# A change to a kernel

A Trainium2 kernel in Tile. Each change is traced through the code before it is run; then its result is given, and at the end why.

## The inputs

From the reference program:

~~~python
D_MODEL = 1024
BATCH = 1
SEQ = 512
DEPTH = 2
N_MIXERS = 2
N_GDN_LAYERS = (DEPTH + N_MIXERS - 1) // N_MIXERS
N_MLA_LAYERS = DEPTH // N_MIXERS
GDN_HEADS = 8
GDN_HEAD_DIM = 128
GDN_KEY_DIM = GDN_HEADS * GDN_HEAD_DIM
GDN_VALUE_DIM = GDN_HEADS * GDN_HEAD_DIM
GDN_CONV = 4
GDN_CHUNK = 64
GDN_IN = 2 * GDN_KEY_DIM + 2 * GDN_VALUE_DIM + 2 * GDN_HEADS
MLA_HEADS = 8
MLA_NOPE = 128
MLA_ROPE = 64
MLA_V = 128
MLA_Q_RANK = 384
MLA_KV_RANK = 256
MLA_IN = MLA_Q_RANK + MLA_KV_RANK + MLA_ROPE
ROPE_THETA = 10000.0
Q_BLOCK = 128
D_FF = ((8 * D_MODEL + 3 * 256 - 1) // (3 * 256)) * 256
N_MOD = 6
EPS = 1e-6
DEPTH_2 = 1
RET_HEADS = 4
RET_QK_DIM = 128
RET_V_DIM = 256
RET_CHUNK = 128
ATTN_Q_HEADS = 16
ATTN_KV_HEADS = 2
ATTN_HEAD_DIM = 64
WINDOW = 128
ATTN_BLOCK = 128
D_FF_2 = -(-8 * D_MODEL // (3 * 256)) * 256
RET_QK = RET_HEADS * RET_QK_DIM
RET_V = RET_HEADS * RET_V_DIM
ATTN_Q = ATTN_Q_HEADS * ATTN_HEAD_DIM
ATTN_KV = ATTN_KV_HEADS * ATTN_HEAD_DIM
def setup_inputs(seed=0):
    out = dict(first_inputs(seed))
    for name, value in second_inputs(seed + 1).items():
        if name != "x":
            out[name + "_2"] = value
    return out
def setup_inputs(seed=0):
    import zlib
    import numpy as np
    out = dict(_drawn_inputs(seed))
    spreads = {}
    factors = {'gdn_norm_g': 3.941,
     'mla_q_norm_g': 8.0,
     'mla_kv_norm_g': 7.739,
     'ln1_g_2': 3.765,
     'b_in_2': 2.796,
     'ret_norm_g_2': 8.0,
     'attn_sinks_2': 64.0,
     'ln2_g_2': 12.15,
     'lnf_g_2': 7.718}
    for name, (base, spread) in spreads.items():
        noise = np.random.default_rng([zlib.crc32(name.encode()), seed]).standard_normal(out[name].shape)
        drawn = base * np.exp(spread * noise) if base else spread * noise
        out[name] = __import__('jax').numpy.asarray(drawn.astype(out[name].dtype))
    for name, factor in factors.items():
        out[name] = (out[name] * factor).astype(out[name].dtype)
    return out
~~~

## The kernel

This version passes the check below. Parts that the changes do not touch are left out, as marked.

~~~python
import itertools
import math
from contextlib import ExitStack, nullcontext
import numpy as np
import concourse.bacc as bacc
import concourse.bass as bass
import concourse.tile as tile
from concourse import mybir
from concourse.bass_utils import run_bass_kernel_spmd
F32 = mybir.dt.float32
F32R = mybir.dt.float32r
I32 = mybir.dt.int32
# ... lines 13 to 16 left out
P = 128
T = 512
D = 1024
KD = 8
NC4 = 4
DFF = 2816
FGROUPS = ((0, 8), (8, 15), (15, 22))
EPS = 1e-6
NEG = -1e30
H1 = 8
def shape_constants():
    f32 = np.float32
    i = np.arange(P)
    c = {}
# ... lines 31 to 37 stand in the diff
    sq.append(np.where(i[None, :] > i[:, None], 0.0, NEG))
    c["c_sq"] = np.ascontiguousarray(np.stack(sq, 1).astype(f32))
    inv = (10000.0 ** (-np.arange(0, 64, 2) / 64)).astype(f32)
    cols = np.zeros((P, 2), f32)
    cols[:, 0] = inv[i % 32]
    cols[:, 1] = np.where((i // 32) % 2 == 0, -1.0, 1.0)
    c["c_col"] = cols
# ... lines 45 to 74 left out
def laid_out(inputs):
    a = {name: np.asarray(x) for name, x in inputs.items()}
    out = {name: a[name] for name in PLAIN}
    out["xT"] = a["x"][0].T.reshape(KD, P, T).transpose(1, 0, 2)
# ... lines 79 to 86 left out
    uq = a["mla_w_uq"].reshape(1, 384, H1, 192)
# ... lines 88 to 92 left out
class Weight:
    def __init__(self, ap, lo=0, hi=None):
        self.ap, self.lo, self.hi = ap, lo, ap.shape[2] if hi is None else hi
# ... lines 96 to 105 left out
HALF = (slice(0, T // 2), slice(T // 2, T))
def mm3(nc, ps, whi, wlo, hhi, hlo, first, last):
    nc.tensor.matmul(ps, whi, hhi, start=first, stop=False)
    nc.tensor.matmul(ps, whi, hlo, start=False, stop=False)
    nc.tensor.matmul(ps, wlo, hhi, start=False, stop=last)
class Loom:
    def __init__(self):
        self.t = 0.0
    def run(self, chains, filler, side=None, every=4):
        at = {g: self.t for g in chains}
        count, tries = 0, 0
        while at:
            ready = [g for g in at if at[g] <= self.t]
            for g in ready:
# ... lines 120 to 122 left out
                if r is END:
# ... lines 124 to 127 left out
            if ready:
                continue
            c = next(filler, END)
            if c is END or c is None:
# ... lines 132 to 134 left out
            else:
                self.t += c
                count, tries = count + 1, 0
                if side is not None and count % every == 0:
# ... lines 139 to 142 left out
def v4(a):
    return a.rearrange("p (c t) -> p c t", c=NC4)
def b4(a):
    return a.rearrange("p (c o) -> p c o", o=1).broadcast_to([P, NC4, P])
CS = [slice(c * P, (c + 1) * P) for c in range(NC4)]
class Norm:
    late = False
    def __init__(self, net, gain, shift=None, pre=None, fresh=None):
        self.net, self.gain, self.shift, self.pre = net, gain, shift, pre
        self.scales = [1.0] if pre is None else [1.0, pre]
# ... lines 153 to 155 left out
    def add(self, n, half=None):
        net, nc = self.net, self.net.nc
        cols = slice(0, T) if half is None else HALF[half]
        x = net.xT[n][:, cols]
        for i, s in enumerate(self.scales):
            sc = s if isinstance(s, float) else s[:, n:n + 1]
            if n == 0:
                nc.scalar.activation(self.acc[i][:, cols], x, AF.Square, scale=sc)
                continue
            sq = net.nm.tile([P, T], F32, name="sq", bufs=3)[:, cols]
            nc.scalar.activation(sq, x, AF.Square, scale=sc)
            if n == KD - 1:
                self.last[i] = sq
            else:
                (nc.gpsimd if half is None else nc.vector).tensor_tensor(self.acc[i][:, cols], self.acc[i][:, cols], sq, op=ALU.add)
    def sums(self, half):
        net, nc = self.net, self.net.nc
        ps = net.s("ssps")
        for i in range(len(self.scales)):
            for c in range(2):
                cs = CS[2 * half + c]
                o = ps[:, 2 * i + c:2 * i + c + 1]
                nc.tensor.matmul(o, self.acc[i][:, cs], net.ones[:, 0:1], start=True, stop=False)
                nc.tensor.matmul(o, self.last[i][:, CS[c]], net.ones[:, 0:1], start=False, stop=True)
        return ps
    def steps(self, half):
# ... lines 182 to 184 left out
        ps = self.sums(half)
# ... lines 186 to 188 left out
        for k in range(KD):
# ... lines 190 to 194 left out
            x = net.xT[k][:, cols]
            t = net.nm.tile([P, T // 2], F32, name="nt", bufs=4)
# ... lines 197 to 231 left out
    def add(self, n, half=None):
# ... lines 233 to 240 left out
        nc.scalar.activation(hi, x, AF.Copy, scale=g)
# ... lines 242 to 245 left out
        ps = self.sums(half)
# ... lines 247 to 255 left out
class Net:
    def __init__(self, tc, I, es):
        self.tc, self.nc, self.I, self.es = tc, tc.nc, I, es
        self.cst = self.pool("cst", 1, es)
        self.sm = self.pool("sm", 4, es)
        self.adp = self.pool("adp", 1, es)
        self.hp = self.pool("hp", 8, es)
        self.xp = self.pool("xp", KD, es)
        self.pp = self.pool("pp", 3, es, space=PSUM)
        self.sp = self.pool("sp", 5, es, space=PSUM)
        self.wide, self.turn, self.lopool, self.quick, self.behind = False, 0, False, False, None
        es.enter_context(tc.manual_schedule(engines={mybir.EngineType.PE}))
    def pool(self, name, bufs, es, **k):
        if k.get("space") is None:
            k["reuse_waits"] = "tile"
        return es.enter_context(self.tc.tile_pool(name=name, bufs=bufs, **k))
# ... lines 272 to 274 left out
    def first(self, gen, offset=300):
# ... lines 276 to 282 left out
        return self.xp.tile([P, T], F32, name=name, tag="x")
    def ps(self, name="ps"):
# ... lines 285 to 289 left out
    def s(self, name="sps"):
        self.turn += 1
        if self.wide and self.turn % 8 < 3:
            return self.bank(name)
        return self.sp.tile([P, T], F32, name=name, tag="sp")
    def constants(self):
        nc, I, cst = self.nc, self.I, self.cst
        self.ones = cst.tile([P, P + 232], F32, name="ones")[:, 0:P]
        nc.vector.memset(self.ones, 1.0)
        self.sq = cst.tile([P, 3, P], F32, name="c_sq")
        self.ident, self.triu, self.mneg_up = (self.sq[:, i, :] for i in range(3))
        col = cst.tile([P, 2], F32, name="c_col")
        nc.scalar.dma_start(col, I["c_col"])
        self.invf, self.ropesign = col[:, 0:1], col[:, 1:2]
    def W(self, name, layer=0):
        return Weight(self.I[name][layer])
    def start(self, pool, small, ab, specs):
        nc, I, sm = self.nc, self.I, self.sm
        xs, xt = [], []
        for k in range(0, KD, 2):
            xt.append(pool.tile([P, 2, T], F32, name="xt", bufs=4))
            nc.sync.dma_start(xt[-1], I["xT"][:, k:k + 2, :])
            xs.extend(xt[-1][:, i, :] for i in range(2))
        vec = self.cst.tile([P, NCOL], F32, name="columns")
        self.crow = self.cst.tile([P, D], F32, name="crow")
        nc.sync.dma_start(self.sq[:, 0, :], I["c_sq"][:, 0, :])
        nc.sync.dma_start(self.crow, I["c"].broadcast_to([P, D]))
        nc.sync.dma_start(vec, I["columns"])
        self.v, at = {}, 0
        for key, _, n in COLUMNS:
            self.v[key] = vec[:, at:at + n]
            at += n
        self.adab, self.bin = self.v["adab"], self.v["bin"]
        with self.tc.high_priority(offset=1000):
            acc = pool.tile([P, 2, T], F32, name="xacc")
            for k in range(NC4):
                sq = acc if k == 0 else pool.tile([P, 2, T], F32, name="xsq", bufs=3)
                if k < NC4 - 1:
                    nc.scalar.activation(sq, xt[k], AF.Square)
                else:
                    nc.vector.tensor_tensor(sq[:, 0, :], xt[k][:, 0, :], xt[k][:, 0, :], op=ALU.mult)
                    nc.scalar.activation(sq[:, 1, :], xt[k][:, 1, :], AF.Square)
# ... lines 332 to 338 left out
            for c in range(NC4):
                for i, x in enumerate((acc, sq)):
                    nc.tensor.matmul(sums[:, c:c + 1], x[:, 0, CS[c]], self.ones[:, 0:1], start=i == 0, stop=i == 1)
# ... lines 342 to 345 left out
            for c in range(NC4):
                if c % 2:
                    lasta = nc.scalar.activation(dg[:, c, :], self.ident, AF.Copy, scale=rs[:, c:c + 1])
# ... lines 349 to 353 left out
            nc.scalar.copy(row, ps)
        self.mod = self.cst.tile([P, 2, 6, KD], F32, name="mod")
        nc.scalar.activation(self.crow, self.crow, AF.Silu)
        self.dt = self.cst.tile([P, 2, H1], F32, name="dtb")
        nc.scalar.dma_start(self.dt[:, 0, :], I["gdn_dt_bias"].broadcast_to([P, H1]))
        nc.scalar.dma_start(self.dt[:, 1, :], I["gdn_a_log"].broadcast_to([P, H1]))
        self.na = self.cst.tile([P, H1], F32, name="na")
# ... lines 361 to 365 left out
        raw = self.cst.tile([P, 2, KD], F32, name="modraw")
# ... lines 367 to 370 left out
        def load(k):
            ws.append([pool.tile([P, D], F32, name="adaw", bufs=8) for _ in range(2)])
            for v, t in enumerate(ws[-1]):
                nc.sync.dma_start(t, I["ada_w"][0, 8 * v + k])
        def reduce(k):
            for v, t in enumerate(ws[k]):
                nc.vector.tensor_tensor_reduce(t, t, self.crow, 1.0, 0.0, ALU.mult, ALU.add, raw[:, v, k:k + 1])
        def columns(k):
            nc.vector.tensor_tensor(self.mod[:, 0, 0:2, k], raw[:, :, k], self.adab[:, 0:16].rearrange("p (v k) -> p v k", v=2)[:, :, k], op=ALU.add)
# ... lines 380 to 382 left out
        def upper(k):
# ... lines 384 to 386 left out
            nc.scalar.activation(hi, xs[k], AF.Identity, scale=g[:, k:k + 1], bias=self.mod[:, 0, 0, k:k + 1])
            nc.scalar.activation(xs[k], xs[k], AF.Identity, scale=g[:, k:k + 1], bias=self.mod[:, 0, 0, k:k + 1])
# ... lines 389 to 426 left out
        nc.scalar.dma_start(self.sq[:, 1:3, :], I["c_sq"][:, 1:3, :])
        nc.vector.tensor_scalar(self.convh, self.convh, 0.5, None, op0=ALU.mult)
        return h, pss[0], pss[1:]
    def rsqrt(self, x, n, out=None, name="rs"):
        nc, sm = self.nc, self.sm
        y = out if out is not None else sm.tile([P, n], F32, name=name + "y")
# ... lines 433 to 439 left out
    def ada(self, layer, vecs):
        nc = self.nc
        while self.behind is None:
            yield
        for v in vecs:
            raw = self.sm.tile([P, KD], F32, name="adaraw", bufs=2)
            for k in range(KD):
                wt = self.adp.tile([P, D], F32, name="adaw", bufs=2)
                nc.sync.dma_start(wt, self.I["ada_w"][layer, 8 * v + k])
                yield
                with self.tc.issue_after(self.behind):
                    nc.vector.tensor_tensor_reduce(wt, wt, self.crow, 1.0, 0.0, ALU.mult, ALU.add, raw[:, k:k + 1])
            o = (layer * 6 + v) * KD
            nc.vector.tensor_tensor(self.mod[:, layer, v, :], raw, self.adab[:, o:o + KD], op=ALU.add)
# ... lines 454 to 459 stand in the diff
        assert kc * n <= 1024
        raw = self.wr.tile([P, kc, n], F32, name="wraw", tag="wraw", align_bytes=self.align)
        at = 0
        for w in ws:
            nc.sync.dma_start(raw[:, :, at:at + w.shape[2]], w)
            at += w.shape[2]
        if self.align is None:
            hi, lo = (self.wp.tile([P, 1088], F32R, name=x, tag=x)[:, self.off:self.off + kc * n].rearrange("p (k n) -> p k n", k=kc) for x in ("whi", "wlo"))
        else:
            hi, lo = (self.wp.tile([P, kc, n], F32R, name=x, tag=x) for x in ("whi", "wlo"))
# ... lines 470 to 476 stand in the diff
        step = 1024 // n
        a, out = 0, ([], [])
        for m in range(-(-w.kn // step)):
            b = a + -(-(w.kn - a) // (-(-w.kn // step) - m))
            hi, lo = self.panel(w.tiles(a, b, c, n))
            out[0].extend(hi[:, i, :] for i in range(b - a))
            out[1].extend(lo[:, i, :] for i in range(b - a))
            a = b
        return out
    def proj(self, ps, wt, h, cols=slice(0, T), ks=None):
        n = len(wt[0])
        for k in range(n) if ks is None else ks:
# ... lines 489 to 515 left out
    def add_to_x(self, n, ps, gate, cols=slice(0, T)):
        x = self.xT[n][:, cols]
        if gate is None:
# ... lines 519 to 521 left out
    def residual(self, w, h, gate, norm, firsts=(), side=lambda: None, pre=None, nh=4):
        pre, wt, fw = pre or {}, {}, []
        loom, done, ready = Loom(), {}, {}
# ... lines 525 to 527 left out
        def get(n):
# ... lines 529 to 531 left out
            elif KD <= n < KD + len(firsts) and len(fw) == n - KD:
                fw.append(firsts[n - KD]())
            self.lopool, self.off = False, 0
        def products():
# ... lines 536 to 549 left out
            for half, cols in enumerate(HALF):
# ... lines 551 to 558 left out
                done[half] = loom.t + (3 if half else 1.2)
                if norm.late:
                    ready[half] = loom.t + 1.8
# ... lines 562 to 564 left out
            for half, cols in enumerate(HALF):
                while ready.get(half, 1e9) > loom.t:
# ... lines 567 to 571 left out
        def statistics(half):
            while done.get(half, 1e9) > loom.t:
                yield 0, 0.3
            yield from norm.steps(half)
            ready.setdefault(half, loom.t + 1.5)
        f = products()
        loom.run([self.first(statistics(0)), self.first(statistics(1))], f)
        loom.t += 10
# ... lines 580 to 584 left out
        ps = self.s(name)
        return [ps[:, 0:256], ps[:, 256:512]]
    def tr4(self, src):
        ps = self.s("trps")
        for cs in CS:
            self.nc.tensor.transpose(ps[:, cs], src[:, cs], self.ident)
        return ps
    def gdn_gates(self, pool, ps):
        nc, I = self.nc, self.I
        abT = self.g_gh("abT")[0:16, :]
        nc.vector.tensor_copy(abT, ps[0:16, :])
        ps = self.s("abps2")
        for c in range(NC4):
            nc.tensor.transpose(ps[:, 16 * c:16 * c + 16], abT[:, CS[c]], self.ident[:16, :16])
# ... lines 599 to 601 left out
        tl = lambda name: pool.tile([P, NC4, H1], F32, name=name)
        bc = lambda a: a.rearrange("p (o h) -> p o h", o=1).broadcast_to([P, NC4, H1])
# ... lines 604 to 618 left out
        nc.scalar.activation(beta, ab[:, :, 8:16], AF.Exp, scale=-1.0)
# ... lines 620 to 623 left out
        ps = self.s("gcps")
# ... lines 625 to 627 left out
        th = lambda name: pool.tile([P, H1, NC4], F32, name=name)
# ... lines 629 to 637 left out
    def gdn_conv(self, t1, ps, ch):
        nc = self.nc
        y, z = t1("cy"), t1("cz")
        if self.quick:
            ps, raw = t1("craw"), ps
            nc.scalar.copy(ps, raw)
        w = lambda i: self.convh[:, i, ch:ch + 1]
        nc.scalar.activation(y, ps, AF.Copy, scale=w(3))
        if ch >= 16:
            for i in (2, 1, 0):
                nc.vector.scalar_tensor_tensor(y[:, 3 - i:T], ps[:, 0:T - 3 + i], w(i), y[:, 3 - i:T], op0=ALU.mult, op1=ALU.add)
        else:
            nc.scalar.activation(z[:, 1:T], ps[:, 0:T - 1], AF.Copy, scale=w(2))
            nc.gpsimd.memset(z[:, 0:1], 0.0)
            nc.vector.scalar_tensor_tensor(y[:, 2:T], ps[:, 0:T - 2], w(1), y[:, 2:T], op0=ALU.mult, op1=ALU.add)
            nc.vector.scalar_tensor_tensor(z[:, 3:T], ps[:, 0:T - 3], w(0), z[:, 3:T], op0=ALU.mult, op1=ALU.add)
            nc.gpsimd.tensor_tensor(y, y, z, op=ALU.add)
        nc.scalar.activation(z, y, AF.Tanh)
        nc.vector.scalar_tensor_tensor(y, z, 1.0, y, op0=ALU.add, op1=ALU.mult)
        return y
    def gdn_keys(self, h, hl, q, k, lp, st):
# ... lines 659 to 661 left out
        for c in range(NC4):
            nc.tensor.matmul(rps[:, CS[c]], self.g_g[:, c, h:h + 1].broadcast_to([P, P]), self.triu, start=True, stop=True)
        dm = self.g_gh("at")
        nc.vector.tensor_tensor(v4(dm), v4(rps), self.mneg_up.rearrange("p (o t) -> p o t", o=1).broadcast_to([P, NC4, P]), op=ALU.add)
        st.qd = self.g_gh("qd")
        nc.scalar.activation(st.qd, rps, AF.Exp)
        for c, cs in enumerate(CS):
# ... lines 669 to 671 left out
        kps = self.tr4(k)
        ss = sm.tile([P, 2, NC4], F32, name="gss")
        junk = self.g_hd.tile([P, 2, T], mybir.dt.bfloat16, name="junk", tag="junk", bufs=1)
        for c, cs in enumerate(CS):
            nc.scalar.activation(junk[:, 0, cs], kps[:, cs], AF.Square, accum_out=ss[:, 0, c:c + 1])
        st.kraw = self.g_gh("kraw")
        nc.scalar.copy(st.kraw, kps)
        yield 0.43, 0
        qps = self.tr4(q)
        for c, cs in enumerate(CS):
# ... lines 682 to 691 left out
        st.nt, st.at = self.g_gh("nt"), dm
        nc.gpsimd.tensor_tensor(v4(st.nt), v4(dm), b4(b[:, 1, :]), op=ALU.mult)
        yield 0.43, 10
        for out, rhs in ((st.nt, k), (st.at, q)):
            ps = self.s("gps")
            for cs in CS:
                nc.tensor.matmul(ps[:, cs], k[:, cs], rhs[:, cs], start=True, stop=True)
            nc.vector.tensor_tensor(out, ps, out, op=ALU.mult)
            if out is st.nt:
                for b in range(4):
                    bs = slice(32 * b, 32 * b + 32)
                    nc.sync.dma_start(lp[16 * hl + 4 * b:16 * hl + 4 * b + 4].rearrange("c j i -> j c i"), v4(st.nt)[bs, :, bs])
            yield 0.85, 0
    def gdn_invert(self, n, lp, out):
# ... lines 706 to 709 left out
        xp = self.g_pr.tile([n, 1024], F32, name="xp")
# ... lines 711 to 713 left out
        for j in range(31):
# ... lines 715 to 717 left out
            for r, e in cut:
                a = e - r
                t = self.g_pr.tile([n, 160], F32, name="xt_", tag="xt_", bufs=2)[:, 0:a * m].rearrange("p (i m) -> p i m", i=a)
                nc.vector.tensor_tensor(t, l3[:, j, r:e].rearrange("p (i o) -> p i o", o=1).broadcast_to([n, a, m]),
                                        x3[:, j, 0:m].rearrange("p (o m) -> p o m", o=1).broadcast_to([n, a, m]), op=ALU.mult)
# ... lines 723 to 731 left out
    def gdn_fetch(self, hl, st, inv):
        st.x, st.xt = self.x("ix"), self.x("ixt")
        for dst, src in zip((st.x, st.xt), inv):
            self.nc.gpsimd.memset(dst, 0.0)
            for b in range(4):
                bs = slice(32 * b, 32 * b + 32)
                self.nc.sync.dma_start(v4(dst)[bs, :, bs], src[16 * hl + 4 * b:16 * hl + 4 * b + 4].rearrange("c i m -> i c m"))
    def gdn_head(self, h, st, v, sg, sc, scans, done):
        nc, sm = self.nc, self.sm
        t2 = self.g_t2
        eg, gl, egl = self.g_eg[:, h, :], self.g_gl[:, h, :], self.g_egl[:, h, :]
        b, nt, x, xt = st.b, st.nt, st.x, st.xt
        kg, kd, vt = t2("kg"), st.kraw, v
        def scaled(out, ps, col):
            for c, cs in enumerate(CS):
                nc.scalar.activation(out[:, cs], ps[:, cs], AF.Copy, scale=col[:, c:c + 1])
        scaled(kg, st.kraw, eg)
# ... lines 749 to 775 stand in the diff
        for cs in CS[1:]:
            nc.tensor.matmul(wps[:, cs], kg[:, cs], xt[:, cs], start=True, stop=True)
        u, wt = vt, kg
        scaled(u, ups, b[:, 0, :])
        nc.scalar.copy(wt[:, P:T], wps[:, P:T])
        yield 1.5, 1
        while self.scans >= scans():
# ... lines 783 to 786 left out
        for c, cs in enumerate(CS):
# ... lines 788 to 806 left out
        for c, cs in enumerate(CS):
# ... lines 808 to 811 left out
        scaled(ot, ops, rs)
        yield 0, 10
        otp = self.tr4(ot)
        o = self.g_gh("of")
        nc.vector.scalar_tensor_tensor(o, otp, self.g_gh_, sg, op0=ALU.mult, op1=ALU.mult)
# ... lines 817 to 819 left out
    def gdn(self):
        nc, I = self.nc, self.I
        w = self.W("gdn_w_in")
        R = dict(side="right")
        tile_ = lambda pool, tag: lambda name: pool.tile([P, T], F32, name=name, tag=tag)
        with ExitStack() as es, ExitStack() as e2, ExitStack() as e3:
            self.weights(es, 2, **R)
            wg = self.wr, self.wp
            with self.tc.tile_pool(name="start", bufs=1, **R) as sp:
                with self.tc.tile_pool(name="startw", bufs=4, **R) as self.wp, self.tc.tile_pool(name="startab", bufs=1, **R) as small:
                    h, abps, pss = self.start(sp, small, self.W("gdn_w_ab").tiles(0, KD, 0, 16),
                                              [(w, c) for c in (0, 1024, P, 1024 + P, 2 * P, 1024 + 2 * P)[:4]])
            self.wr, self.wp = wg
            gh, g1 = self.pool("gh", 25, es, **R), self.pool("gd1", 1, es, **R)
            self.g_t1 = self.g_t2 = tile_(self.pool("gt", 23, e2, **R), "gt")
# ... lines 835 to 842 stand in the diff
            loom = Loom()
            gates = self.gdn_gates(g1, abps)
            keyed, cut = [0], (0, H1)
# ... lines 846 to 861 stand in the diff
                when = lambda: keyed[0] >= i - 2
                return [(self.w(w, P * i), h, conv(("q", i), self.g_t1, i), when),
                        (self.w(w, 1024 + P * i), h, conv(("k", i), self.g_t1, 8 + i), when)]
            def vg(i):
                when = lambda: len(of) >= i - 6
                return [(self.w(w, 2048 + P * i), h, conv(("v", i), self.g_t2, 16 + i), when),
                        (self.w(w, 3072 + P * i), h, gate(i), when)]
# ... lines 869 to 872 left out
            order = [(qk, i) for i in range(2, H1)] + [(vg, i) for i in range(H1)]
            F = self.stream([t for make, i in order for t in make(i)])
            side = self.ada(0, (2, 3, 4))
            until = lambda *keys: all(ready.get(k, 1e9) <= loom.t for k in keys)
            def keys():
                yield 0, 7
                yield from self.first(gates, 300)
                for i in range(H1):
# ... lines 881 to 886 left out
                    yield from self.gdn_keys(i, i - cut[g], got.pop(("q", i)), got.pop(("k", i)), lps[g], sts[i])
# ... lines 888 to 892 left out
            def invert():
                for g in range(len(cut) - 1):
# ... lines 895 to 897 left out
                    self.quick = True
                    yield 0, 4
                    yield from self.gdn_invert(16 * (cut[g + 1] - cut[g]), lps[g], inv[g])
                    self.quick = False
                    ready["inv", g] = loom.t + 10
            def heads(first):
                def fetch(i):
# ... lines 905 to 909 left out
                    ready["x", i] = loom.t + 6
                while todo:
# ... lines 912 to 914 left out
                    if ("x", i) not in ready:
# ... lines 916 to 920 left out
                    for n, r in enumerate(self.gdn_head(i, sts[i], got.pop(("v", i)), got.pop(("g", i)), scb[0][:, CS[first]], scans, lambda o: split(i, o))):
                        yield r
                        if n == 11 and todo and ("x", todo[0]) not in ready:
                            fetch(todo[0])
            def rest():
                while True:
                    r = next(F, END)
                    if r is END:
# ... lines 929 to 933 left out
            def split(i, o):
                hi, lo = (gh.tile([P, T], F32R, name=x, tag="gh") for x in ("ohi", "olo"))
                self.split(hi, lo, o)
                oh[i], of[i], ready["o", i] = (hi, lo), True, loom.t + 2
            self.xT = [None] * KD
            pre, wo = {}, self.W("gdn_w_out")
            def load_x():
                for k in range(KD):
                    self.xT[k] = self.x("xT")
                    nc.sync.dma_start(self.xT[k], I["xT"][:, k, :])
            def spare(n):
                wt = ([], [])
                for j in range(2):
                    raw = self.g_t2("oraw").rearrange("p (k n) -> p k n", k=4)
                    nc.sync.dma_start(raw, wo.tiles(4 * j, 4 * j + 4, n * P, P)[0])
                    hi, lo = (self.g_t2(x).bitcast(F32R).rearrange("p (k n) -> p k n", k=4) for x in ("owh", "owl"))
                    self.split(hi, lo, raw)
# ... lines 951 to 953 left out
            def tail():
# ... lines 955 to 959 left out
                for k in range(KD):
                    while not until(("o", k)):
                        if len(ns) == 2 and len(of) > 4:
                            ns.append(2)
                            pre[2] = [spare(2), self.ps("ops"), KD]
                            for kk in range(k):
                                product(2, kk)
# ... lines 967 to 973 stand in the diff
                    for n in ns:
                        product(n, k)
                        yield Q3
            fill = rest()
            todo = list(range(H1))
            scb, self.scans, self.wide = [], 0, False
            scans = lambda: 2
            loom.run([self.first(heads(i), 100) for i in range(LANES)] + [self.first(keys(), 600), self.first(invert(), 100)], fill, side, 2)
            loom.t += 100
# ... lines 983 to 988 left out
            if self.xT[0] is None:
# ... lines 990 to 993 left out
    def ffn_weights(self, l):
        names = ("gate", "up", "down")
# ... lines 996 to 999 left out
    def ffn(self, l, before, first, gate, norm, firsts, side=None):
        nc, h = self.nc, before.h
        wg, wu, wd = self.ffn_weights(l)
        with ExitStack() as es:
            fa, fs = self.pool("ffa", 8, es), self.pool("ffs", 2, es)
            sg, a = {}, None
            def gate_done(c):
                def done(ps):
                    sg[c] = fs.tile([P, T], F32, name="fsg")
                    if before.late:
                        nc.vector.tensor_tensor(sg[c], ps, before.row, op=ALU.mult)
                        nc.scalar.activation(sg[c], sg[c], AF.Silu)
                        nc.gpsimd.tensor_tensor(sg[c], sg[c], before.row, op=ALU.mult)
                    else:
                        nc.scalar.activation(sg[c], ps, AF.Silu)
                return done
            def up_done(c, a):
                def done(ps):
                    ar = fs.tile([P, T], F32, name="far")
                    self.behind = nc.vector.tensor_tensor(ar, ps, sg.pop(c), op=ALU.mult).ins
# ... lines 1020 to 1034 left out
            for n, _ in enumerate(self.stream(specs[len(first):])):
                if side is not None and n % 5 == 0:
                    next(side, None)
            if side is not None:
# ... lines 1039 to 1042 left out
    def rope_tables(self, t):
        nc, I = self.nc, self.I
# ... lines 1045 to 1047 left out
        nc.sync.dma_start(pi, I["positions"].broadcast_to([P, T]))
# ... lines 1049 to 1084 left out
    def latent_norm(self, xs, gain, width, out):
# ... lines 1086 to 1091 left out
        ps = self.s("lnps")
        for c, cs in enumerate(CS):
# ... lines 1094 to 1110 left out
    def mla(self, h, first, gate, norm, firsts):
        nc, I, sm = self.nc, self.I, self.sm
        scale = 192.0 ** -0.5
        with ExitStack() as es:
# ... lines 1115 to 1117 left out
            mask = self.pool("mmask", 1, es).tile([P, T], F32, name="mask")
            dgs = self.pool("mdg", 4, es)
            nc.gpsimd.memset(mask[:, 0:384], 0.0)
            nc.scalar.dma_start(mask[:, 384:512], I["c_sq"][:, 3, :])
            loom, ready = Loom(), {}
            until = lambda *keys: all(ready.get(k, 1e9) <= loom.t for k in keys)
            cq, ckv, hkv, hq = [], [t("ckv"), t("ckv")], ([tr("kvh"), tr("kvh")], [tr("kvl"), tr("kvl")]), ([], [])
            for c, ps in zip(ckv, first):
                nc.scalar.copy(c, ps)
            kr = t("kr")
            nc.scalar.copy(kr, first[2])
            self.rotate(t, kr, 32, self.cos, self.sin)
            def latent(ps):
                cq.append(t("cq"))
                nc.scalar.copy(cq[-1], ps)
                if len(cq) == 3:
                    ready["cq"] = loom.t + 1
            def norms():
                yield from self.latent_norm(ckv, self.v["mkv"], 256, hkv)
                ready["hkv"] = loom.t + 2
# ... lines 1138 to 1147 left out
            kn, v, qn, qr, opsum, of, oh, left = {}, {}, {}, {}, {}, {}, {}, [4] * H1
# ... lines 1149 to 1202 left out
            def attend():
                while units:
# ... lines 1205 to 1225 left out
                    for j, tp in zip(two, self.two(qi, "mtp")):
# ... lines 1227 to 1229 left out
                        ((nc.scalar.copy, nc.vector.tensor_copy)[j])(pts[j][:, 0:nk], tp[:, 0:nk])
                    yield 0.214 * (qi + 1), 1.2
                    for j in two:
# ... lines 1233 to 1235 left out
                        for kj in range(qi + 1):
                            vt = v[p, kj // 2][:, 256 * (kj % 2) + P * j:256 * (kj % 2) + P * (j + 1)]
                            nc.tensor.matmul(opsum[hh][:, qs], vt, pts[j][:, CS[kj]], start=kj == 0, stop=kj == qi)
# ... lines 1239 to 1245 left out
            loom.run([self.first(norms(), 300)] + [self.first(attend(), 300) for _ in range(2)], f)
            loom.t += 100
# ... lines 1248 to 1255 left out
    def ret_head(self, hh, t, c, q, k, v, sg, bank, done):
        nc, sm = self.nc, self.sm
        kt = self.tr4(k)
        kd = t("rkd")
        nc.scalar.activation(kd, kt, AF.Copy, scale=c.kdec[:, hh:hh + 1])
        sps = self.s("rsc")
        for cs in CS:
            nc.tensor.matmul(sps[:, cs], k[:, cs], q[:, cs], start=True, stop=True)
        st = t("rst_")
        bc = lambda a: a[:, hh, :].rearrange("p (o t) -> p o t", o=1).broadcast_to([P, NC4, P])
        nc.vector.tensor_tensor(v4(st), v4(sps), bc(c.intra), op=ALU.mult)
        nc.gpsimd.tensor_tensor(v4(q), v4(q), bc(c.qdec), op=ALU.mult)
# ... lines 1268 to 1271 left out
        for i, cs in enumerate(CS):
# ... lines 1273 to 1296 left out
        for i in range(NC4):
            half = slice(256 * (i % 2), 256 * (i % 2) + 256)
            o, y = ops[i // 2][:, half], yn[i // 2][:, half]
            if i % 2:
                nc.scalar.activation(y, o, AF.Identity, scale=rs[:, i:i + 1], bias=var[:, 1, i:i + 1])
# ... lines 1302 to 1304 left out
        for j in range(2):
            tp = self.s("rtp")
            for i, cs in enumerate(CS):
# ... lines 1308 to 1310 left out
            nc.vector.scalar_tensor_tensor(sg[j], tp, c.rgh[:, f:f + 1], sg[j], op0=ALU.mult, op1=ALU.mult)
            done(sg[j])
            yield 0.43, 0
    def swa_tile(self, i, t, c, q, bank, done):
        nc, sm = self.nc, self.sm
        g, rows = i // 4, (slice(0, 64), slice(64, 128))
        sink = c.sink[:, 2 * i:2 * i + 2].rearrange("p (e o) -> p e o", o=1).broadcast_to([P, 2, 2])
        o = bank("so")
        for u in range(2):
            at = [(x, 256 * x + (0 if 2 * u + x else P), 256 * x + 256) for x in range(2)]
            sc = [self.s("ssc"), self.s("ssc")]
            for x, a, z in at:
                b = 2 * u + x
                for e in range(2):
                    nc.tensor.matmul(sc[e][:, a:z], q[rows[e], CS[b]], c.kdup[g][rows[e], (b + 1) * P - (z - a):(b + 1) * P], start=True, stop=True)
# ... lines 1326 to 1328 left out
            for e in range(2):
                for x, a, z in at:
                    nc.vector.tensor_tensor_reduce(ex[e][:, a:z], sc[e][:, a:z], c.mask[:, 256 - (z - a):256], 1.0, NEG, ALU.add, ALU.max, m[:, e, x:x + 1])
            nc.vector.scalar_tensor_tensor(m, m, 0.125, sink, op0=ALU.mult, op1=ALU.max)
            nc.vector.tensor_scalar(nm, m, -1.0, None, op0=ALU.mult)
            for e in range(2):
                for x, a, z in at:
                    nc.scalar.activation(ex[e][:, a:z], ex[e][:, a:z], AF.Exp, bias=nm[:, e, x:x + 1], scale=0.125, accum_out=su[:, e, x:x + 1])
# ... lines 1337 to 1341 left out
            for e in range(2):
                for x, a, z in at:
                    if e:
                        nc.vector.tensor_scalar(ex[e][:, a:z], ex[e][:, a:z], rs[:, e, x:x + 1], None, op0=ALU.mult)
                    else:
                        nc.scalar.activation(ex[e][:, a:z], ex[e][:, a:z], AF.Copy, scale=rs[:, e, x:x + 1])
            yield 0.0017 * sum(2 * (z - a) for _, a, z in at) / 2, 10
            pt = []
            for e in range(2):
# ... lines 1351 to 1356 left out
                (nc.vector.tensor_copy if e else nc.scalar.copy)(pt[e][:, a:T], tp[:, a:T])
            yield 0.107 * (8 if u else 6), 1.5
            for x, a, z in at:
                b = 2 * u + x
                for y in range(a, z, P):
                    kc = b + 1 - (z - y) // P
                    for e in range(2):
                        nc.tensor.matmul(o[rows[e], CS[b]], c.vt[:, kc * P + 64 * g:kc * P + 64 * g + 64], pt[e][:, y:y + P],
# ... lines 1365 to 1367 left out
    def block2(self, before, first, norm, firsts):
        nc, I, sm, h = self.nc, self.I, self.sm, before.h
        w = self.W("w_in_2")
        with ExitStack() as es:
# ... lines 1372 to 1378 left out
            for k in range(KD):
                nc.sync.dma_start(away[:, k, :], self.xT[k])
# ... lines 1381 to 1383 left out
            for i in range(2):
                x = self.adp.tile([P, 2, T], F32, name="tab", tag="adaw", bufs=2)
                nc.scalar.dma_start(x, I["c_rope"][:, 2 * i:2 * i + 2, :])
# ... lines 1387 to 1390 left out
            nc.vector.tensor_scalar(c.rgh, self.v["ret"], 0.5, None, op0=ALU.mult)
            c.kdec = load("kdec", 4, I["c_kdec"])
            c.sink = load("sink", 16, I["attn_sinks_2"].broadcast_to([P, 16]))
            c.intra, c.qdec = (t(x).rearrange("p (h t) -> p h t", h=4) for x in ("intra", "qdec"))
            nc.scalar.dma_start(c.intra, I["c_intra"])
            nc.scalar.dma_start(c.qdec, I["c_qdec"].rearrange("(o h) t -> o h t", o=1).broadcast_to([P, 4, P]))
            brv = [t("brv"), t("brv")]
# ... lines 1398 to 1404 stand in the diff
            oa, ob, raw = ([], []), ([None] * KD, [None] * KD), {}
            mg, th = [None] * KD, {}
            def biased(name, ps, b):
                x = t(name)
                nc.vector.tensor_tensor(x, ps, before.row, op=ALU.mult)
                nc.scalar.activation(x, x, AF.Identity, bias=self.bin[:, b:b + 1])
                return x
            def rot(key, b, half):
                def done(ps):
                    o = 0 if half == 64 else 2
                    got[key], ready[key] = self.rotate(t, biased("rx", ps, b), half, tab[o], tab[o + 1]), loom.t + 15
                return done
            def silu(hh, j):
                def done(ps):
# ... lines 1419 to 1421 left out
                    nc.scalar.activation(s, y, AF.Tanh, scale=0.5)
                    nc.vector.scalar_tensor_tensor(s, s, 1.0, y, op0=ALU.add, op1=ALU.mult)
                    got["g", hh, j], ready["g", hh, j] = s, loom.t + 2
                return done
            def values(hh):
# ... lines 1427 to 1433 left out
                def products(g):
                    def run(ps, wt):
                        for i in range(2):
                            cs = CS[2 * g + i]
# ... lines 1438 to 1442 left out
                def done(g):
                    def run(ps):
                        x = t("rv")
                        for i in range(2):
                            a = slice(256 * i, 256 * (i + 1))
                            nc.vector.scalar_tensor_tensor(x[:, a], ps[:, a], before.col[:, 2 * g + i:2 * g + i + 1],
                                                           brv[hh // 2][:, 256 * (hh % 2):256 * (hh % 2 + 1)], op0=ALU.mult, op1=ALU.add)
                        got["v", hh, g], ready["v", hh, g] = x, loom.t + 1.5
                    return run
                return [(weights, products(g), done(g)) for g in range(2)]
            def gate(key, b):
                def done(ps):
                    th[key] = t("gth")
                    nc.vector.tensor_tensor(th[key], ps, before.row, op=ALU.mult)
                    nc.scalar.activation(th[key], th[key], AF.Tanh, bias=binh[:, b:b + 1], scale=0.5)
                return (self.w(w, b * P), h, done)
            def branch_a(n):
                def done(ps):
                    mg[n] = self.x("mg")
                    nc.vector.scalar_tensor_tensor(mg[n], th.pop(("a", n)), 1.0, ps, op0=ALU.add, op1=ALU.mult)
                    if n == KD - 1:
                        del oa[0][:], oa[1][:]
                        for i in list(raw):
                            halves(i, raw.pop(i))
                return (self.w(self.W("w_ret_out_2"), n * P), oa, done, lambda: len(oa[0]) == KD)
            mh = ([], [])
            def branch_b(n):
                def done(ps):
# ... lines 1471 to 1477 left out
                    self.xT[n] = self.x("xT")
                    nc.sync.dma_start(self.xT[n], away[:, n, :])
                return (self.w(self.W("w_attn_out_2"), n * P), ob, done, lambda: all(ob[0]))
# ... lines 1481 to 1483 left out
            def swa_out(i):
                def done(ps):
                    if oa[0]:
                        raw[i] = t("sof")
                        nc.scalar.copy(raw[i], ps)
# ... lines 1489 to 1502 left out
            def vals(ps):
                x = biased("sv", ps, 33)
                ready["sv"] = loom.t + 1
                got["sv"] = x
# ... lines 1507 to 1530 left out
            def chain(bank):
                while heads:
# ... lines 1533 to 1535 left out
                    yield from self.ret_head(hh, t, c, got.pop(("q", hh)), got.pop(("k", hh)), [got.pop(("v", hh, g)) for g in range(2)],
                                             [got.pop(("g", hh, j)) for j in range(2)], bank, ret_out)
                while tiles:
# ... lines 1539 to 1541 left out
                    if "sv" in got:
                        vps = self.tr4(got.pop("sv"))
                        c.vt = t("svt")
                        nc.vector.tensor_copy(c.vt, vps)
                        yield 0.43, 1
                    yield from self.swa_tile(i, t, c, got.pop(("sq", i)), bank, swa_out(i))
            self.wide = False
            loom.run([self.first(chain(bank), 200) for bank in (self.bank, self.s)], f)
            loom.t += 100
# ... lines 1551 to 1572 left out
            row = net.nm.tile([P, T // 2], F32, name="nt", bufs=4)
# ... lines 1574 to 1617 left out
def kernel(**inputs):
    nc = bacc.Bacc("TRN2", target_bir_lowering=False, num_devices=1)
    arrays, I = {}, {}
    for name, a in {**laid_out(inputs), **shape_constants()}.items():
        arrays[f"in_{name}_dram"] = a
        I[name] = nc.dram_tensor(f"in_{name}_dram", a.shape, mybir.dt.from_np(a.dtype), kind="ExternalInput").ap()
# ... lines 1624 to 1628 left out
~~~

## The check

Each version is built for the chip and then run in the instruction-level simulator with its race detector on. The run must end, and the outputs must be finite and agree with the reference within bounds. A version can fail by a data race, a semaphore race, a deadlock, NaN or inf, wrong values, a read of memory that it has not written, or a refusal by the build. The simulator fills memory that was never written with NaN and refuses most reads of bytes that still belong to an earlier tile. Tile gives a tile its slot at its first write; tiles of one tag take their slots in the order in which the code first writes them, while other ready work may be reordered; a deadlock over slots is found when the kernel is built.

## Change 1, to the kernel above

~~~diff
--- before.py
+++ after.py
@@ -31,7 +31,7 @@
     sq = [np.eye(P), (i[:, None] <= i[None, :]) * 1.0]
     sq.append(np.where(i[:, None] <= i[None, :], 0.0, NEG))
     sq.append(np.where(i[None, :] <= i[:, None], 0.0, NEG))
-    for s in (32, 64):
+    for s in (32,):
         same = (i[:, None] // (2 * s)) == (i[None, :] // (2 * s))
         low = ((i[:, None] // s) % 2 == 1) & ((i[None, :] // s) % 2 == 0)
         sq.append((same & low) * 1.0)
@@ -454,6 +454,8 @@
     def split(self, dst_hi, dst_lo, raw, pool=False):
         self.nc.scalar.copy(dst_hi, raw)
         (self.nc.gpsimd if pool else self.nc.vector).tensor_tensor(dst_lo, raw, dst_hi.bitcast(F32), op=ALU.subtract)
+    def ahead(self):
+        return self.tc.high_priority(offset=1000) if self.quick else nullcontext()
     def panel(self, ws):
         nc = self.nc
         kc, n = ws[0].shape[1], sum(w.shape[2] for w in ws)
@@ -470,7 +472,7 @@
         parts = 2 if kc > 1 else 1
         cut = [kc * i // parts for i in range(parts + 1)]
         for a, b in zip(cut, cut[1:]):
-            with self.tc.high_priority(offset=1000) if self.quick else nullcontext():
+            with self.ahead():
                 self.split(hi[:, a:b, :], lo[:, a:b, :], raw[:, a:b, :], pool=self.lopool)
         return hi, lo
     def cols(self, w, c=0, n=P):
@@ -749,27 +751,35 @@
         last = nc.vector.tensor_tensor(v4(kd), v4(st.kraw), b4(egl), op=ALU.mult)
         if h == 0:
             self.behind = last.ins
-        m4 = lambda i: self.lev[:, i, :].rearrange("p (o t) -> p o t", o=1).broadcast_to([P, NC4, P])
-        for lv in range(2):
-            y = t2("iy")
-            yps = self.s("yps")
-            for cs in CS:
-                nc.tensor.matmul(yps[:, cs], nt[:, cs], x[:, cs], start=True, stop=True)
-            nc.vector.tensor_tensor(v4(y), v4(yps), m4(lv), op=ALU.mult)
-            if lv == 0:
-                vps = self.tr4(v)
-                scaled(vt, vps, b[:, 2, :])
-            yield 1.3, 1.8
-            if lv == 0:
-                p1 = self.s("p1")
-                for cs in CS:
-                    nc.tensor.matmul(p1[:, cs], xt[:, cs], y[:, cs], start=True, stop=True)
-                nc.vector.tensor_tensor(x, p1, x, op=ALU.add)
-            p2 = self.s("p2")
-            for cs in CS:
-                nc.tensor.matmul(p2[:, cs], y[:, cs], xt[:, cs], start=True, stop=True)
-            nc.vector.tensor_tensor(xt, p2, xt, op=ALU.add)
-            yield 1.3, 1.8
+        y = t2("iy")
+        yps = self.s("yps")
+        for cs in CS:
+            nc.tensor.matmul(yps[:, cs], nt[:, cs], x[:, cs], start=True, stop=True)
+        nc.vector.tensor_tensor(v4(y), v4(yps), self.lev.rearrange("p (o t) -> p o t", o=1).broadcast_to([P, NC4, P]), op=ALU.mult)
+        vps = self.tr4(v)
+        scaled(vt, vps, b[:, 2, :])
+        yield 1.3, 1.8
+        p1 = self.s("p1")
+        for cs in CS:
+            nc.tensor.matmul(p1[:, cs], xt[:, cs], y[:, cs], start=True, stop=True)
+        nc.vector.tensor_tensor(x, p1, x, op=ALU.add)
+        p2 = self.s("p2")
+        for cs in CS:
+            nc.tensor.matmul(p2[:, cs], y[:, cs], xt[:, cs], start=True, stop=True)
+        nc.vector.tensor_tensor(xt, p2, xt, op=ALU.add)
+        yield 1.7, 1.8
+        up, low = slice(0, 64), slice(64, P)
+        y2 = t2("iy")
+        yps = self.s("yps")
+        for cs in CS:
+            nc.tensor.matmul(yps[low, cs][:, up], nt[up, cs][:, low], x[up, cs][:, up], start=True, stop=True)
+        nc.vector.tensor_copy(v4(y2)[low, :, up], v4(yps)[low, :, up])
+        yield 0.5, 1.2
+        p2 = self.s("p2")
+        for cs in CS:
+            nc.tensor.matmul(p2[up, cs][:, up], y2[low, cs][:, up], xt[low, cs][:, low], start=True, stop=True)
+        nc.vector.tensor_tensor(v4(xt)[up, :, low], v4(p2)[up, :, up], v4(xt)[up, :, low], op=ALU.add)
+        yield 0.5, 1.2
         ups, wps = self.s("ups"), self.s("wps")
         for cs in CS:
             nc.tensor.matmul(ups[:, cs], xt[:, cs], vt[:, cs], start=True, stop=True)
@@ -835,8 +845,8 @@
             self.g_hd, self.g_pr = self.pool("ghd", 2, e2, **R), self.pool("gpr", 1, e3, **R)
             self.g_dr = gdr = self.pool("gdr", 2, es, space=bass.MemoryType.DRAM)
             self.g_gh = tile_(gh, "gh")
-            self.lev = g1.tile([P, 2 * P + 24], F32, name="lev")[:, 0:2 * P].rearrange("p (l n) -> p l n", l=2)
-            nc.scalar.dma_start(self.lev, I["c_sq"][:, 4:6, :])
+            self.lev = g1.tile([P, 2 * P + 24], F32, name="lev")[:, 0:P]
+            nc.scalar.dma_start(self.lev, I["c_sq"][:, 4, :])
             self.g_gh_ = g1.tile([P, 1], F32, name="gh_")
             nc.vector.tensor_scalar(self.g_gh_, self.v["gdn"], 0.5, None, op0=ALU.mult)
             got, ready, sts, of, lps, inv = {}, {}, {}, {}, {}, {0: [], 1: []}
@@ -846,16 +856,18 @@
             group = lambda i: int(i >= cut[1])
             def conv(key, t, ch):
                 def done(ps):
-                    got[key], ready[key] = self.gdn_conv(t, ps, ch), loom.t + 8
+                    with self.ahead():
+                        got[key], ready[key] = self.gdn_conv(t, ps, ch), loom.t + 8
                 return done
             def gate(i):
                 def done(ps):
                     sg = self.g_t2("sg")
-                    if self.quick:
-                        ps, raw = self.g_t2("graw"), ps
-                        nc.scalar.copy(ps, raw)
-                    nc.scalar.activation(sg, ps, AF.Tanh, scale=0.5)
-                    nc.vector.scalar_tensor_tensor(sg, sg, 1.0, ps, op0=ALU.add, op1=ALU.mult)
+                    with self.ahead():
+                        if self.quick:
+                            ps, raw = self.g_t2("graw"), ps
+                            nc.scalar.copy(ps, raw)
+                        nc.scalar.activation(sg, ps, AF.Tanh, scale=0.5)
+                        nc.vector.scalar_tensor_tensor(sg, sg, 1.0, ps, op0=ALU.add, op1=ALU.mult)
                     got["g", i], ready["g", i] = sg, loom.t + 3
                 return done
             def qk(i):
@@ -967,7 +979,7 @@
                                 yield Q3
                         elif len(of) > 5 and 3 not in pre:
                             pre[3] = [spare(3), None, 0]
-                        elif self.xT[0] is None and len(of) > 2:
+                        elif self.xT[0] is None and all(("x", i) in ready for i in range(H1)):
                             load_x()
                         else:
                             yield None
@@ -1398,7 +1410,7 @@
             for j in range(2):
                 nc.scalar.dma_start(brv[j], I["b_in_2"][:, 1024 + T * j:1024 + T * (j + 1)].broadcast_to([P, T]))
             c.mask = ctile("smask", 256)
-            nc.scalar.dma_start(c.mask[:, 0:P], I["c_sq"][:, 6, :])
+            nc.scalar.dma_start(c.mask[:, 0:P], I["c_sq"][:, 5, :])
             nc.scalar.dma_start(c.mask[:, P:256], I["c_sq"][:, 3, :])
             loom, got, ready = Loom(), {}, {}
             until = lambda *keys: all(ready.get(k, 1e9) <= loom.t for k in keys)
~~~

### Trace

1. The hunks in order.
- `for s in (32,)` drops one plane of `c_sq`.
- `ahead()` is new, and `panel` uses it.
- `gdn_head` unrolls the two inverse levels. Level 1 becomes 64-wide matmuls between partition halves, using the tag "gt" tile `y2` and "sp" banks.
- `lev` becomes one [P, P] view loaded from plane 4.
- `conv` and `gate` run their evacuations under `ahead()`.
- The condition for `load_x` (pool `xp`, tag "x", 8 slots) changes.
- The `smask` plane index goes from 6 to 5.

2. Planes of `c_sq`. The appends give 0 eye, 1 `<=`, 2 and 3 the NEG masks, 4 the s=32 mask, then `sq.append(np.where(i[None, :] > i[:, None], 0.0, NEG))` at 5. It stood at 6 with two loop trips. `c.mask[:, 0:P]` now reads plane 5, the same content. Readers of 0, 1:3 and 3 lie below the removed plane. DRAM shapes come from `a.shape`, so the tensor shrinks to [128, 6, 128]. No printed reader of plane 6 remains.

3. `lev`. The tile keeps its width of 280 columns and the view is `[:, 0:P]`. The DMA `I["c_sq"][:, 4, :]` is [128, 128] into [128, 128], so all bytes read are written. The use `self.lev.rearrange("p (o t) -> p o t", o=1).broadcast_to([P, NC4, P])` has the same shape as `m4(0)` had. The bytes match.

4. Level 0. Old `lv == 0` did the yps products, the mask, `tr4(v)`, the scaling of `vt`, a yield, p1 into x, p2 into xt, and a yield. The new lines do the same in the same order. Four yields remain in total, so the `n == 11` test in `heads` meets the same place, apart from yields spent waiting in `while self.scans >= scans():`. The `self.s` calls remain yps, trps, p1, p2, yps, p2, so the `turn` rotation is unchanged.

5. Does the narrowed level 1 compute the same numbers? Old: y = (nt^T x) masked by the s=64 plane, which is rows 64..127 and columns 0..63. `x` is zeroed by `memset(dst, 0.0)`, receives 32-wide diagonal blocks, and gains xt^T y from level 0. There y is nonzero only inside a 64 block, so x is block diagonal by 64. For columns 0..63 only contraction rows 0..63 contribute. New: lhsT `nt[up, cs][:, low]` is K=64, M=64, rhs `x[up, cs][:, up]` is K=64, N=64, and the output is partitions 64..127 with 64 columns. That is exactly the surviving block, and the mask there was 1. For c=0 the columns are 0..63 of the bank, for c=3 384..447.

6. The second product. Old p2 = y^T xt with y nonzero at rows low, columns up. Hence p2 has rows up, and the xt rows in low are nonzero only at columns low. New: `y2[low, cs][:, up]` against `xt[low, cs][:, low]`, output `p2[up, cs][:, up]`. The add reads `v4(p2)[up, :, up]` and adds into `v4(xt)[up, :, low]`. Columns 0..63 of p2 map to columns 64..127 of xt, both [64, 4, 64]. The result goes to the right block, and the rest of xt formerly received zeros.

7. Are the half-array operands legal? First product: both SBUF operands start at partition 0 and the output at 64. Second: both at 64 and output at 0. The Trainium skill's TensorE page takes the row from where lhsT and rhs start and the column from where the output starts, at 0/32/64/96; both positions comply. The DVE copy reads and writes from partition 64, and the add has one PSUM input and one SBUF input, both at 0. Its dtype is fp32. There is no pair of SBUF inputs in different quadrants.

8. Unwritten bytes. `y2` is a fresh "gt" tile of which only partitions 64..127, columns 0..63 of each chunk are written. The only reader is `y2[low, cs][:, up]`, the same set. `yps` and `p2` are read at exactly the written columns and partitions. Each matmul is `start=True, stop=True` with nothing accumulating, so clearing bits over the bank's written quadrants loses no data.

9. Could two row tiles write one bank at once? The PSUM page warns that different row tiles on one bank collide. The yps matmuls all use rows 0..63, the p2 matmuls all rows 64..127, and each set has its own tile from `self.s`. Live PSUM tiles take separate banks. A bank passes on only after its DVE reader, which waits for those matmuls. p2's matmuls also need y2, hence the yps matmuls. Nothing overlaps.

10. Ordering to the consumers. `ups` matmuls read the whole of xt after the DVE add, and Tile records that dependency through the tile. x is read by yps after the p1 add. Both hold.

11. `ahead()`. `nullcontext` is imported, and `self.quick` is set False in `Net.__init__`. In `gate`, `ps, raw = self.g_t2("graw"), ps` rebinds the parameter of `done`, as before. Could raised priority deadlock the "gt" slots? First writes of one tag keep code order whatever the priority, and PE keeps program order by `manual_schedule`. The code order of craw, cy, cz, graw and sg is unaltered. A raised instruction lacking its slot waits for a release whose readers do not depend on it unless the code order itself required that. No new cycle appears.

12. `load_x`. `gdn_fetch` takes `self.x("ix")` and `self.x("ixt")`, two of eight slots in the same tag as xT. Eight xT tiles written before a pending fetch would hold every slot, since xT lives on into the residual. The old test `len(of) > 2` did not itself rule that out. The new one, `all(("x", i) in ready for i in range(H1))`, does, provided `fetch` sets the key with its allocation; `ready["x", i] = loom.t + 6` is printed as part of it, with lines 905 to 909 left out. Heads still running then only need to finish reading x and xt, and they read no xT. If the test never holds inside `tail`, `if self.xT[0] is None:` after the run covers it; its body is left out.

13. Could the earlier or later yield times break a wait? The printed waits compare with `loom.t` or lists, and shorter costs only shift the interleaving. The shifted code order of "gt" allocations between lanes cannot be counted from the printed lines; the tile count per head is unchanged.

14. Weighing. The algebra, plane indices, partitions and written regions all close. The riskiest new access is the partial `y2` tile read by the cross-half matmul, closed by `nc.vector.tensor_copy(v4(y2)[low, :, up], v4(yps)[low, :, up])`. The remaining doubt is a slot deadlock from changed interleaving, and the `load_x` condition reduces it. The forecast is a pass.

Verdict before the run: it passes the check (chance of passing: 86 in 100).

### Result

The version passed the check. It also gave the right result on a Trainium2 chip.

## Why change 1 passed

A near version deadlocked:

~~~text
DeadlockException: Deadlock detected!
Tile adaw_4597 (needed by I-4598, InstDMACopy from kernel.py::448) is waiting for a slot of tag 'adaw' (without tag= or offset=, a tile's tag is its name) of pool 'adp' (bufs=2); all of that tag's slots are held by adaw_4542, adaw_4568.
Tile ix_3491 (needed by I-3493, InstMemset from kernel.py::737) is waiting for a slot of tag 'x' of pool 'xp' (bufs=8); all of that tag's slots are held by xT_3428, xT_3430, xT_3432, xT_3434, xT_3436, xT_3438, xT_3440, xT_3442.
If the tiles on a line above must be live at the same time, raise bufs= for their tag or give some of them another tag.
  line 1637, in kernel: with tile.TileContext(nc) as tc:
~~~

From that version to this one:

~~~diff
--- before.py
+++ after.py
@@ -857,5 +857,5 @@
             def conv(key, t, ch):
                 def done(ps):
-                    with nullcontext():
+                    with self.ahead():
                         got[key], ready[key] = self.gdn_conv(t, ps, ch), loom.t + 8
                 return done
@@ -863,5 +863,5 @@
                 def done(ps):
                     sg = self.g_t2("sg")
-                    with nullcontext():
+                    with self.ahead():
                         if self.quick:
                             ps, raw = self.g_t2("graw"), ps
@@ -980,5 +980,5 @@
                         elif len(of) > 5 and 3 not in pre:
                             pre[3] = [spare(3), None, 0]
-                        elif self.xT[0] is None and len(of) > 2:
+                        elif self.xT[0] is None and all(("x", i) in ready for i in range(H1)):
                             load_x()
                         else:
~~~

The likeliest break was the shared "x" tag, eight slots. `load_x()` writes eight `xT` tiles that stay live until the residual, while each `gdn_fetch` needs two more slots through `st.x, st.xt = self.x("ix"), self.x("ixt")`.

The near version loads once `len(of) > 2`, so a head not yet fetched can come later in the code. Its message shows that: `ix_3491`, needed by the `InstMemset` I-3493, waits while `xT_3428` to `xT_3442`, eight tiles, hold every slot. Those tiles cannot be released before the heads have fed the output projection. The `adaw` line is likely a consequence; the message does not name its link.

`all(("x", i) in ready for i in range(H1))` delays the load until all eight heads are fetched. The rule comes from the code and the message. The near version also lacks `self.ahead()` in two places; no run separates those, but the message fits the load condition.

The narrowed inverse level holds because x and xt are block diagonal by 64 there: the dropped products are exact zeros or fell where the old mask was zero, and `y2` is read only where `nc.vector.tensor_copy(v4(y2)[low, :, up], v4(yps)[low, :, up])` writes.

The trace in hindsight. The forecast was right. Step 12 decided it: two slots per fetch, eight held by `xT`, and the new condition; the near version's message confirms that mechanism. It rested partly on lines 905 to 909, left out. Steps 5, 6 and 8 close the algebra and the partial tile; recounted, six planes, four yields and six `self.s` calls agree. Only step 13 is inexact in its details: the second yield rose from 1.3 to 1.7 while the two after it fell to 0.5, and `while self.scans >= scans():` is a printed wait on a counter; its conclusion, a shifted interleaving, stands. Step 11's "No new cycle appears" was argued generally, and step 13 left the "gt" interleaving open; the clean build settles both for this version. The check and the chip run settle the values.

To carry over. When an early load fills every slot of a tag with tiles that cannot be released before pending work that also allocates from that tag, check that its condition makes every such allocation come first in code order, rather than counting finished work.
